# A change to a kernel

A Trainium2 kernel in Tile. Each change is traced through the code before it is run; then its result is given, and at the end why.

## The inputs

From the reference program:

~~~python
D_MODEL = 1024
BATCH = 1
SEQ = 1024
DEPTH = 1
MIX_WIDTH = D_MODEL
CONV_CH = MIX_WIDTH // 2
RWKV_CH = MIX_WIDTH - CONV_CH
RWKV_HEAD = 64
RWKV_HEADS = RWKV_CH // RWKV_HEAD
CONV_WIDTH = 31
LORA_W = 64
LORA_A = 64
LORA_G = 128
RWKV_PROJ = 3 * RWKV_CH + LORA_W + LORA_A + LORA_G
IN_PROJ = 2 * CONV_CH + RWKV_PROJ
RWKV_SPLITS = [RWKV_CH, 2 * RWKV_CH, 3 * RWKV_CH, 3 * RWKV_CH + LORA_W, 3 * RWKV_CH + LORA_W + LORA_A]
PEER_HEADS = 8
PEER_NKEYS = 128
PEER_EXPERTS = PEER_NKEYS * PEER_NKEYS
PEER_DQ = 256
PEER_TOPK = 16
PEER_CHUNK = 128
RMS_EPS = 1e-6
LN_EPS = 1e-5
GN_EPS = 64e-5
kernel_name = 'hymba_conv_rwkv7_peer_adaln_block'
F32 = jnp.float32
_drawn_inputs = setup_inputs
def setup_inputs(seed: int = 0) -> dict:
    key = jax.random.key(seed)
    ks = iter(jax.random.split(key, 32))
    def nrm(shape, scale):
        return scale * jax.random.normal(next(ks), shape, jnp.float32)
    def gain(shape):
        return 1.0 + nrm(shape, 0.02)
    L = DEPTH
    return {
        'x': nrm((BATCH, SEQ, D_MODEL), 1.0),
        'c': nrm((BATCH, D_MODEL), 1.0),
        'ada_w': nrm((L, D_MODEL, 6 * D_MODEL), D_MODEL ** -0.5),
        'ada_b': nrm((L, 6 * D_MODEL), 0.02),
        'norm_mix_g': gain((L, D_MODEL)),
        'w_in': nrm((L, D_MODEL, IN_PROJ), D_MODEL ** -0.5),
        'conv_dw_w': nrm((L, CONV_WIDTH, CONV_CH), CONV_WIDTH ** -0.5),
        'conv_dw_b': nrm((L, CONV_CH), 0.02),
        'conv_ln_w': gain((L, CONV_CH)),
        'conv_ln_b': nrm((L, CONV_CH), 0.02),
        'rwkv_mu': jax.random.uniform(next(ks), (L, RWKV_PROJ), jnp.float32),
        'rwkv_w0': jax.random.uniform(next(ks), (L, RWKV_CH), jnp.float32, -6.0, 1.0),
        'rwkv_w2': nrm((L, LORA_W, RWKV_CH), 0.5 * LORA_W ** -0.5),
        'rwkv_a0': nrm((L, RWKV_CH), 0.1),
        'rwkv_a2': nrm((L, LORA_A, RWKV_CH), 0.5 * LORA_A ** -0.5),
        'rwkv_g2': nrm((L, LORA_G, RWKV_CH), LORA_G ** -0.5),
        'rwkv_k_k': 0.85 + nrm((L, RWKV_CH), 0.02),
        'rwkv_k_a': gain((L, RWKV_CH)),
        'rwkv_r_k': nrm((L, RWKV_HEADS, RWKV_HEAD), 0.1),
        'rwkv_gn_w': gain((L, RWKV_CH)),
        'rwkv_gn_b': nrm((L, RWKV_CH), 0.02),
        'w_out': nrm((L, MIX_WIDTH, D_MODEL), MIX_WIDTH ** -0.5),
        'norm_ffn_g': gain((L, D_MODEL)),
        'peer_w_q': nrm((L, D_MODEL, PEER_HEADS * PEER_DQ), D_MODEL ** -0.5),
        'peer_sub_keys': nrm((L, PEER_HEADS, 2, PEER_NKEYS, PEER_DQ // 2), (PEER_DQ // 2) ** -0.5),
        'peer_u': nrm((L, PEER_EXPERTS, D_MODEL), D_MODEL ** -0.5),
        'peer_v': nrm((L, PEER_EXPERTS, D_MODEL), (PEER_HEADS * PEER_TOPK) ** -0.5),
        'final_g': gain((D_MODEL,)),
    }
def setup_inputs(seed=0):
    import zlib
    import numpy as np
    out = dict(_drawn_inputs(seed))
    spreads = {}
    factors = {'ada_b': 3.018,
     'norm_mix_g': 5.505,
     'conv_dw_b': 64.0,
     'conv_ln_w': 64.0,
     'conv_ln_b': 64.0,
     'rwkv_w2': 18.248,
     'rwkv_a0': 5.381,
     'rwkv_k_k': 24.2,
     'rwkv_k_a': 3.486,
     'rwkv_gn_w': 64.0,
     'rwkv_gn_b': 64.0,
     'norm_ffn_g': 64.0,
     'final_g': 9.455,
     'peer_w_q': 3.251,
     'peer_sub_keys': 3.223,
     'peer_u': 3.934,
     'peer_v': 3.241}
    for name, (base, spread) in spreads.items():
        noise = np.random.default_rng([zlib.crc32(name.encode()), seed]).standard_normal(out[name].shape)
        drawn = base * np.exp(spread * noise) if base else spread * noise
        out[name] = __import__('jax').numpy.asarray(drawn.astype(out[name].dtype))
    for name, factor in factors.items():
        out[name] = (out[name] * factor).astype(out[name].dtype)
    return out
~~~

## The kernel

This version passes the check below. Parts that the changes do not touch are left out, as marked.

~~~python
import math
from contextlib import ExitStack
import concourse.bass as bass
import concourse.tile as tile
from concourse import mybir
from concourse.masks import make_identity
from concourse._compat import with_exitstack
F32 = mybir.dt.float32
F32R = mybir.dt.float32r
I32 = mybir.dt.int32
U32 = mybir.dt.uint32
AF = mybir.ActivationFunctionType
ALU = mybir.AluOpType
AX = mybir.AxisListType
PSUM = bass.MemoryType.PSUM
DRAM = bass.MemoryType.DRAM
T = 1024
D = 1024
KB = D // 128
TAPS = 31
C = 64
NH = 8
TOPK = 16
def _groups():
    out, ends, n = [], [], 0
    for lo, hi in ((0, TOPK // 2), (TOPK // 2, TOPK)):
        for a in range(hi):
            b0, b1 = lo // (a + 1), hi // (a + 1)
            if b0 == b1:
                continue
            if out and len(ends) == (lo > 0) and out[-1][2:] == [b0, b1 - b0] and out[-1][0] + out[-1][1] == a:
                out[-1][1] += 1
            else:
                out.append([a, 1, b0, b1 - b0])
            n += b1 - b0
        ends.append(n)
    return out, ends
GROUPS, (NCAND8, NCAND) = _groups()
RMS_EPS = 1e-6
LN_EPS = 1e-5
GN_EPS = 64e-5
NEG = -3.0e38
ESCALE = -math.exp(-0.5)
COLS = {}
_o = 0
for _n, _w in (("c", 8), ("g_mix", 8), ("g_ffn", 8), ("g_fin", 8), ("mu", 14), ("dw_b", 4), ("ln_w", 4),
               ("ln_b", 4), ("k_k", 4), ("k_a", 4), ("r_k", 4), ("gn_w", 4), ("gn_b", 4), ("a0", 4),
               ("dw_w", 4 * TAPS), ("ada_b", 48)):
    COLS[_n] = (_o, _w)
    _o += _w
NCOL = _o
MACROS = [128, 128, 256, 256, 256]
GATHER = (0, 3, 6, 7)
GE = 4
RUN_EXPERTS = True
BIAS = {('use', 'DVE'): 0.0, ('useg', 'POOL'): 0.0, ('a', 'PE'): 0.0}
DoneDict = dict
ORDER = 'blcdaghy'
ROWS, PSA, CONV = 3, 2, 'vvgg'
HG = (2, 8)
AHEAD = {('fetch', None): 1000, ('use', None): 1000, ('useg', None): 1000, ('b', None): 2500, ('d', None): 2000,
         ('g', None): 2000, ('h', None): 2000, ('c', None): 1500, ('taps', None): 300}
FIRST = {'a': 3000, 'b': 2000, 'l': 1500, 'c': 500, 'd': 1000}
LEAD = 'xs'
HU = 2
SHARE = 4
GVP, GAP = 1.5, 1.5
class Op:
    __slots__ = ("eng", "fn", "a", "k", "outs", "ins", "dur", "lag", "dma")
    def __init__(self, eng, fn, a, k, outs, ins, dur, lag, dma=0.0):
        self.eng, self.fn, self.a, self.k, self.outs, self.ins = eng, fn, a, k, outs, ins
        self.dur, self.lag, self.dma = dur, lag, dma
class Wait:
    __slots__ = ("cond",)
    def __init__(self, cond):
        self.cond = cond
def _free(ap):
    n = 1
    for s in list(ap.shape)[1:]:
        n *= int(s)
    return n
def _isap(x):
    return isinstance(x, bass.AP)
class Eng:
    def __init__(self, name, eng):
        self._n, self._e = name, eng
    def __getattr__(self, m):
        fn = getattr(self._e, m)
        n = self._n
        def make(*a, **k):
            aps = [x for x in a if _isap(x)] + [x for x in k.values() if _isap(x)]
            out = k.get("out", a[0] if a else None)
            outs = [out.name]
            if n == "PE":
                mov = a[2] if len(a) > 2 else k["in_"]
                cols = _free(mov)
                st = a[1]
                cols = max(cols, _free(st))
                if m == "transpose" or (int(st.shape[0]) <= 64 and _free(st) <= 64):
                    dur = cols * 0.85
                elif mov.dtype == F32:
                    dur = cols * 1.68
                else:
                    dur = max(cols * 0.422, 107)
                lag = 330
            elif n == "ACT":
                dur = _free(out) / 1.2 + 93 + 92 * sum(_free(x) == 1 for x in aps if x is not out)
                if any(x.space == PSUM for x in aps):
                    dur -= 44
                lag = 100
# ... lines 111 to 139 left out
class Issue:
# ... lines 141 to 148 left out
        self.by = {}
# ... lines 150 to 154 left out
    def tile(self, pool, shape, dt, name, tag, bufs):
        t = pool.tile(shape, dt, name=name, tag=tag, bufs=bufs)
        ring = self.rings.setdefault((id(pool), tag), [])
        if len(ring) >= bufs:
            old = ring.pop(0)
            self.wr[t.name] = self.ac.get(old, 0.0)
            self.by[t.name] = None
        ring.append(t.name)
        return t
    def start(self, op):
        s = self.free.get(op.eng, 0.0)
        for n in op.ins:
            if self.by.get(n) != op.eng:
                s = max(s, self.wr.get(n, 0.0))
        return s
# ... lines 170 to 236 left out
def block_kernel(ctx, tc, xT, cols, ada_w, w_in, w0, w2a2, g2, w_out, w_q, keysT, peer_uv, peer_uT, outT, dbg=None):
# ... lines 238 to 240 left out
    V, A, PE, G = Eng("DVE", nc.vector), Eng("ACT", nc.scalar), Eng("PE", nc.tensor), Eng("POOL", nc.gpsimd)
    def LD(out, in_):
        nb = _free(out) * 4 * int(out.shape[0])
        return Op("SP", nc.sync.dma_start, (out, in_), {}, [out.name], [in_.name, out.name], 60, 0, dma=nb / 360.0)
    def ST(out, in_):
        nb = _free(out) * 4 * int(out.shape[0])
        return Op("ACT", nc.scalar.dma_start, (out, in_), {}, [out.name], [in_.name, out.name], 60, 0, dma=nb / 360.0)
    def GA(out, src, idx):
        return Op("POOL", nc.gpsimd.indirect_dma_start, (),
                  dict(out=out, out_offset=None, in_=src, in_offset=bass.IndirectOffsetOnAxis(ap=idx, axis=0)),
                  [out.name], [idx.name, out.name], 1050, 0, dma=2920.0)
    const = ctx.enter_context(tc.tile_pool(name="const", bufs=1))
    gat = ctx.enter_context(tc.tile_pool(name="gat", bufs=1))
    dram = ctx.enter_context(tc.tile_pool(name="dram", bufs=1, space=DRAM))
    psumC = ctx.enter_context(tc.tile_pool(name="psumC", bufs=1, space=PSUM))
    sel = ctx.enter_context(tc.tile_pool(name="sel", bufs=1))
    first = ExitStack()
    const1 = first.enter_context(tc.tile_pool(name="const1", bufs=1))
    act = first.enter_context(tc.tile_pool(name="act", bufs=1))
    rw = first.enter_context(tc.tile_pool(name="rw", bufs=1))
    gts = first.enter_context(tc.tile_pool(name="gts", bufs=1))
    psum = first.enter_context(tc.tile_pool(name="psum", bufs=1, space=PSUM))
    psumD = first.enter_context(tc.tile_pool(name="psumD", bufs=1, space=PSUM))
    second = {}
    def tl(pool, shape, name, tag=None, bufs=1, dt=F32):
        return iss.tile(pool, shape, dt, name, tag or name, bufs)
    def pA():
        return tl(psum, [128, 512], "pA", bufs=PSA)
    def pB(shape=(128, 4, 128)):
        return tl(psum, list(shape), "pB", bufs=3)
    def pC():
        return tl(psumC, [128, 512], "pC", bufs=1)
    def pL():
        return tl(psum, [128, 512], "pL", bufs=1)
    def pD():
        return tl(psumD, [128, 512], "pD", bufs=1)
    def pO(n):
        return pC() if n % 2 else tl(second["psum"], [128, 512], "po", bufs=1)
    def dump(name, ap):
        if dbg is not None and name in dbg:
            nc.sync.dma_start(dbg[name], ap)
    NT = sum(MACROS) // 128
    GT_ = [i for i in range(NT) if i in GATHER]
    DT_ = [i for i in range(NT) if i not in GATHER]
    ND = len(DT_)
    NTD = 128 * ND
    WB = 4
    SB = 2
    XB = 3
    CB = {}
    done = DoneDict(x1=0, xblk=0, taps=0, s=0, sused=0, xs=0, yin=0, ymt=0, conv=0, B=0, ym=0, sel=0, ada=0, fetch=0, used=0, lock=0, G=0)
    def soonest(*ways):
        return min(ways, key=lambda w: iss.free.get(w[-2]._n, 0.0) + w[-1])[0]
    def lock():
        return Wait(lambda: not done["lock"])
    vec, gps = nc.vector, nc.gpsimd
    col = const.tile([128, NCOL], F32, name="col")
    nc.sync.dma_start(col, cols)
    def cv(name, i=0, n=None):
        o, w = COLS[name]
        return col[:, o + i:o + i + (w - i if n is None else n)]
    ident = const.tile([128, 128], F32, name="ident")
    make_identity(nc, ident)
    onesD = const.tile([128, 128], F32, name="onesD")
    vec.memset(onesD, 1.0 / D)
    onesC = const1.tile([128, 128], F32, name="onesC")
    vec.memset(onesC, 1.0 / 512)
    oneh = const1.tile([128, 128], F32, name="oneh")
# ... lines 309 to 311 left out
    oneh64 = const1.tile([128, 128], F32, name="oneh64")
    vec.tensor_scalar(oneh64, oneh, 1.0 / 64, None, op0=ALU.mult)
    def select(out, src, pattern, base, cm, op, fill=0.0):
        gps.affine_select(out=out, in_=src, pattern=pattern, base=base, channel_multiplier=cm,
                          compare_op=op, fill=fill)
    MID = C // 2 - 1
    tri = const1.tile([128, 2, 128], F32, name="tri")
    scr = iss.tile(gat, [128, 128], F32, "scr", "row", ROWS)
    scr2 = iss.tile(gat, [128, 128], F32, "scr2", "row", ROWS)
# ... lines 321 to 331 left out
    gmask = const1.tile([128, 2, C], F32, name="gmask")
# ... lines 333 to 339 left out
    idc = const1.tile([128, C], F32, name="idc")
    vec.tensor_copy(idc[0:64], ident[0:64, 0:64])
    vec.tensor_copy(idc[64:128], ident[64:128, 64:128])
    NLEV = int(math.log2(C))
    lmask = const1.tile([128, NLEV, C], I32, name="lmask")
    work = iss.tile(gat, [128, 4, C], I32, "work", "row", ROWS)
# ... lines 346 to 356 left out
    lmaskT = const1.tile([128, NLEV, C], I32, name="lmaskT")
# ... lines 358 to 364 left out
    iota = const.tile([128, 128], F32, name="iota")
    gps.iota(iota, pattern=[[1, 128]], base=0, channel_multiplier=0, allow_small_or_imprecise_dtypes=True)
    w0b = const1.tile([128, 512], F32, name="w0b")
    w2a2_sb = const1.tile([128, 512], F32, name="w2a2_sb")
    g2_sb = const1.tile([128, 512], F32, name="g2_sb")
    epsc = {}
    for i, e in enumerate((RMS_EPS, LN_EPS, GN_EPS)):
        epsc[e] = const.tile([128, 1], F32, name="eps%d" % i)
        vec.memset(epsc[e], e)
    onemu = const1.tile([128, 14], F32, name="onemu")
    vec.tensor_scalar(onemu, cv("mu"), -1.0, 1.0, op0=ALU.mult, op1=ALU.add)
    oneka = const1.tile([128, 4], F32, name="oneka")
# ... lines 377 to 379 left out
    sc_col = const1.tile([128, 8], F32, name="sc_col")
# ... lines 381 to 383 left out
    ones1 = const1.tile([128, 1], F32, name="ones1")
    vec.memset(ones1, 1.0)
    sc_bc = iss.tile(gat, [128, 8, 128], F32, "sc_bc", "u2", 1)
    vec.tensor_copy(sc_bc, sc_col.unsqueeze(2).to_broadcast([128, 8, 128]))
    modc = const.tile([128, 48], F32, name="modc")
    a_mix = const1.tile([128, 8], F32, name="a_mix")
    a_ffn = const.tile([128, 8], F32, name="a_ffn")
    SH1, SC1, GT1, SH2, SC2, GT2 = (modc[:, 8 * i:8 * i + 8] for i in range(6))
    carry = const1.tile([128, 14], F32, name="carry")
    vec.memset(carry, 0.0)
    halo = const1.tile([128, 4, TAPS - 1], F32, name="halo")
    vec.memset(halo, 0.0)
    S = const1.tile([128, 4, 64], F32, name="S")
    vec.memset(S, 0.0)
    def weights(src, wtag):
        wt = []
        for hf in range(2):
            wt.append(tl(act if wtag == "A" else sel, [128, 4, 128], "wt" + wtag, bufs=WB))
            yield LD(wt[hf], src[:, 4 * hf:4 * hf + 4])
        return lambda k: wt[k // 4][:, k % 4, :]
# ... lines 404 to 431 left out
    def rsqrt(out, t, x, eps):
        yield A.activation(out, x, AF.Abs_reciprocal_sqrt, bias=epsc[eps] if eps else 0.0)
        yield V.scalar_tensor_tensor(t, x, eps, out, op0=ALU.add, op1=ALU.mult)
        yield V.scalar_tensor_tensor(t, t, -0.5, out, op0=ALU.mult, op1=ALU.mult)
        yield V.scalar_tensor_tensor(out, t, 1.5, out, op0=ALU.add, op1=ALU.mult)
    def mods(x, acol, shcol, n, pool, tag, ps):
        yield from norm(x, n, pool, tag, ps)
        yield from affine(x, acol, shcol)
    def norm(x, n, pool, tag, ps, wide=None):
        if wide is not None:
            yield A.activation(wide, x, AF.Square)
        for k in range(KB):
            if wide is None:
                sq = tl(pool, [128, n], "sq" + tag)
                yield A.activation(sq, x[:, k, :], AF.Square)
            yield PE.matmul(ps[:, :n], onesD, sq if wide is None else wide[:, k, :], start=k == 0, stop=k == KB - 1)
        rs = tl(sel, [128, n], "rsC", tag="qT") if tag == "C" else tl(pool, [128, n], "rs" + tag)
        sq = tl(pool, [128, n], "sq" + tag)
        yield from rsqrt(rs, sq, ps[:, :n], RMS_EPS)
        kn = 1024 // n
        for k in range(0, KB, kn):
            yield V.tensor_tensor(x[:, k:k + kn, :], x[:, k:k + kn, :],
                                  rs.unsqueeze(1).to_broadcast([128, kn, n]), op=ALU.mult)
    def affine(x, acol, shcol):
        for k in range(KB):
            if shcol is not None:
                yield A.activation(x[:, k, :], x[:, k, :], AF.Identity, scale=acol[:, k:k + 1],
                                   bias=shcol[:, k:k + 1])
            else:
                yield A.activation(x[:, k, :], x[:, k, :], AF.Copy, scale=acol[:, k:k + 1])
    xT_v = xT.rearrange("(k p) t -> p k t", p=128)
    outT_v = outT.rearrange("(k p) t -> p k t", p=128)
    XS, YM, YIN, SC, SEL = {}, {}, {}, {}, {}
# ... lines 465 to 479 left out
        nt, i0 = n // 128, t0 // 128
# ... lines 481 to 490 left out
        def proj(b):
            wt = yield from weights(w_in[b], "A")
            ps = pA()
            for k in range(KB):
                yield PE.matmul(ps[:, :n], wt(k), u[:, k, :], start=k == 0, stop=k == KB - 1)
            return ps[:, :n]
# ... lines 497 to 520 left out
    def stream_l():
        t0 = 0
        for n in MACROS:
            yield from macro_l(t0, n)
            t0 += n
    def macro_l(t0, n):
        nt, i0 = n // 128, t0 // 128
# ... lines 528 to 531 left out
        yield Wait(lambda: done["taps"] == 4 * (t0 // 128) + 4 * nt)
        rs = tl(act, [128, 256], "rsL")[:, :n]
        ps = pL()[:, :n]
        for c in range(4):
            yield PE.matmul(ps, onesC, cb[:, c, :], start=c == 0, stop=c == 3)
        yield A.copy(rs, ps)
        yield V.tensor_tensor(cb, cb, rs.unsqueeze(1).to_broadcast([128, 4, n]), op=ALU.subtract)
        ps = pL()[:, :n]
        for c in range(4):
# ... lines 541 to 543 left out
        sq = tl(act, [128, 256], "sqL")[:, :n]
        yield from rsqrt(rs, sq, ps, LN_EPS)
        yield V.tensor_tensor(cb, cb, rs.unsqueeze(1).to_broadcast([128, 4, n]), op=ALU.mult)
        yield Wait(lambda: done["ymt"] >= i0 + nt)
        for c in range(4):
# ... lines 549 to 556 left out
    def taps_pe(yin, o, c, n):
        ps = pL()[:, :n]
        for j in range(TAPS):
            if j % 2 == 0:
                dg = tl(act, [128, 2, 128], "dg", tag=("sqL", "rsL")[j // 2 % 2])
            yield A.activation(dg[:, j % 2, :], ident, AF.Copy, scale=cv("dw_w", c * TAPS + j, 1))
            if j % 2 or j == TAPS - 1:
                for q in range(j - j % 2, j + 1):
                    yield PE.matmul(ps, dg[:, q % 2, :], yin[:, c, q:q + n], start=q == 0, stop=q == TAPS - 1)
        yield A.activation(o, ps, AF.Identity, bias=cv("dw_b", c, 1))
    def taps_pool(yin, o, c, n):
        yield A.activation(o, yin[:, c, 0:n], AF.Identity, scale=cv("dw_w", c * TAPS, 1), bias=cv("dw_b", c, 1))
        for j in range(1, TAPS):
            t = tl(act, [128, 256], "tap", bufs=2)[:, :n]
            yield A.activation(t, yin[:, c, j:j + n], AF.Copy, scale=cv("dw_w", c * TAPS + j, 1))
            yield G.tensor_tensor(o, o, t, op=ALU.add)
    def taps_dve(yin, o, c, n):
        yield V.tensor_scalar(o, yin[:, c, 0:n], cv("dw_w", c * TAPS, 1), cv("dw_b", c, 1),
                              op0=ALU.mult, op1=ALU.add)
        for j in range(1, TAPS):
            yield V.scalar_tensor_tensor(o, yin[:, c, j:j + n], cv("dw_w", c * TAPS + j, 1), o,
                                         op0=ALU.mult, op1=ALU.add)
    def stream_taps(kind):
        t0 = 0
        for n in MACROS:
            yield Wait(lambda: t0 in CB)
            for c in range(4):
                if CONV[c] == kind:
                    yin, cb = CB[t0]
                    yield from dict(p=taps_pe, g=taps_pool, v=taps_dve)[kind](yin, cb[:, c, :], c, n)
                    done["taps"] += n // 128
            t0 += n
    def stream_y():
        for i in range(NT):
            yield Wait(lambda: done["ym"] >= i - 2)
            YM[i] = tl(act, [128, 8, 128], "ym", bufs=3)
            done["ymt"] = i + 1
    def stream_b():
        for i in range(NT):
            yield from rwkv_tile(i)
            done["B"] = i + 1
    def rt(name, tag=None, shape=(128, 4, 128)):
        return tl(rw, list(shape), name, tag=tag)
    def have(i, n):
        m = sum(1 for k in range(len(MACROS)) if sum(MACROS[:k + 1]) <= 128 * i)
        return lambda: done["xblk"] >= sum(MACROS[:m]) // 128 * 14 + MACROS[m] // 128 * n
    def rwkv_tile(i):
# ... lines 604 to 612 left out
        yield V.tensor_tensor(z, pz, w0b, op=ALU.add)
# ... lines 614 to 616 left out
        yield A.activation(z, z, AF.Tanh, scale=0.5)
        yield V.tensor_scalar(z, z, 0.5, 0.5, op0=ALU.mult, op1=ALU.add)
# ... lines 619 to 621 left out
        P = rt("P", "P")
# ... lines 623 to 646 left out
        yield PE.matmul(pn, oneh, t1, start=True, stop=True)
# ... lines 648 to 657 left out
        yield A.activation(gs, gl, AF.Tanh, scale=0.5)
        yield V.tensor_scalar(gs, gs, 0.5, 0.5, op0=ALU.mult, op1=ALU.add)
        AR = rt("AR", shape=(128, 4, 2, 128))
        BK = rt("BK", shape=(128, 4, 2, 2, C))
        yield V.scalar_tensor_tensor(AR[:, :, 0, :], kk, -1.0, Px, op0=ALU.mult, op1=ALU.mult)
        yield V.tensor_mul(AR[:, :, 1, :], r, P)
        yield V.scalar_tensor_tensor(kk, a, 1.0, kk, op0=ALU.add, op1=ALU.mult)
# ... lines 665 to 668 left out
        MT = rt("MT", "z", (128, NH, C))
        L = rt("L", shape=(128, NH, C))
        GR = rt("GR", shape=(128, 2, NH, C))
# ... lines 672 to 688 left out
        UV = [rt("UV%d" % c, ("Pn", "Px")[c], (128, NH, 64)) for c in range(2)]
# ... lines 690 to 725 left out
        def some():
            for op in extra:
                if op is None:
                    return
                yield op
# ... lines 731 to 733 left out
        TT = rt("TT", shape=(128, NH, C))
        yield A.copy(TT, idc.unsqueeze(1).to_broadcast([128, NH, C]))
        def both(k, p, pT):
            yield V.copy_predicated(Tc, lmask[:, k:k + 1, :].to_broadcast([128, NH, C]), p)
            yield V.copy_predicated(TT, lmaskT[:, k:k + 1, :].to_broadcast([128, NH, C]), pT)
# ... lines 739 to 771 left out
        WT = rt("WT", "k2")
# ... lines 773 to 808 left out
        yield PE.matmul(pm, oneh64, y, start=True, stop=True)
# ... lines 810 to 813 left out
        yield PE.matmul(pv, oneh64, sq, start=True, stop=True)
        rs = rt("yrs", "kk")
        yield from rsqrt(rs, sq, pv, GN_EPS)
        pg = pB()
        for p in range(4):
            yield PE.matmul(pg[:, p, :], g2_sb[:, p * 128:(p + 1) * 128], gs, start=True, stop=True)
        yield V.tensor_mul(y, y, rs)
        for p in range(4):
            yield V.scalar_tensor_tensor(y[:, p, :], y[:, p, :], cv("gn_w", p, 1), bon[:, p, :],
# ... lines 823 to 827 left out
    def stream_c():
        yield Wait(lambda: done["yin"])
        yield from ada_dve(range(4, 12), "C", pC, (sel, [128, 512], "adarow", "qT"))
        yield V.scalar_tensor_tensor(a_ffn, SC2, 1.0, cv("g_ffn"), op0=ALU.add, op1=ALU.mult)
        done["ada"] = 1
        t0 = 0
        for n in MACROS:
            yield from macro_c(t0, n)
            t0 += n
    def macro_c(t0, n):
        nt, i0 = n // 128, t0 // 128
        u2 = tl(sel, [128, 8, 256], "uC")[:, :, :n]
# ... lines 840 to 866 left out
        st = []
        for i in range(nt):
            dump("x1%d" % (t0 + 128 * i), u2[:, :, i * 128:(i + 1) * 128])
            s = dict(x1d=tl(dram, [128, 8, 128], "x1d", bufs=NT))
            if i0 + i in GT_:
                s["u2d"] = tl(dram, [128, 1024], "u2d", bufs=NT)
            yield LD(s["x1d"], u2[:, :, i * 128:(i + 1) * 128])
            st.append(s)
        wide = tl(gat, [128, 2, 8, 128], "sqw2", tag="row", bufs=ROWS)[:, 0] if not t0 and n == 128 else None
        yield from norm(u2, n, sel, "C", pC(), wide)
        yield from affine(u2, a_ffn, SH2)
# ... lines 878 to 884 left out
                        yield LD(u2T[:, :, m:m + 128], u2[:, :, i * 128:(i + 1) * 128])
                        continue
                    for q in range(2):
                        ps = pC()
                        for k in range(4):
                            yield PE.transpose(ps[:, k * 128:(k + 1) * 128], u2[:, q * 4 + k, i * 128:(i + 1) * 128], ident)
                        uh = tl(sel, [128, 512], "uh", tag="qT")
                        yield A.copy(uh, ps)
                        yield LD(st[i]["u2d"][:, q * 512:(q + 1) * 512], uh)
                    st[i]["put"] = 1
            kt = tl(sel, [128, 2, 128], "kt")
            yield LD(kt, keysT[h])
            qT = tl(sel, [128, 2, 256], "qT")
            for j in range(2):
                wt = yield from weights(w_q[2 * h + j], "C")
                ps = pC()[:, :n]
                for k in range(KB):
                    yield PE.matmul(ps, wt(k), u2[:, k, :], start=k == 0, stop=k == KB - 1)
                yield A.copy(qT[:, j, :n], ps)
            for i in range(nt):
                ps = pC()
                for j in range(2):
                    yield PE.matmul(ps[:, j * 128:(j + 1) * 128], qT[:, j, i * 128:(i + 1) * 128], kt[:, j, :],
                                    start=True, stop=True)
                yield Wait(lambda: done["sused"] >= done["s"] - 1)
                s = SC[done["s"]] = tl(sel, [128, 2, 128], "s", bufs=2)
                yield A.copy(s, ps[:, 0:256].rearrange("p (j n) -> p j n", j=2))
                done["s"] += 1
    def stream_d():
        t0 = 0
        for n in MACROS:
            nt, i0 = n // 128, t0 // 128
            t0 += n
            yield Wait(lambda: i0 + nt - 1 in SEL)
            st = [SEL[i0 + i] for i in range(nt)]
            for s in st:
                s.update(sv=tl(sel, [128, NH, 2, TOPK], "sv", bufs=2),
                         si=tl(sel, [128, NH, 2, TOPK], "si", bufs=2, dt=U32))
            hg = HG[min(i0, len(HG) - 1)]
            for h0 in range(0, NH, hg):
                for h in range(h0, h0 + hg):
                    for i in range(nt):
                        k = done["sused"]
                        yield Wait(lambda: done["s"] > k)
                        s = SC.pop(k)
                        for j in range(2):
                            yield from top16(s[:, j, :], st[i]["sv"][:, h, j, :], st[i]["si"][:, h, j, :], 128, 128)
                        done["sused"] += 1
                for i in range(nt):
                    yield from select_experts(st[i], i0 + i, h0, hg)
            for i in range(nt):
                yield from selected(st[i], i0 + i)
                done["sel"] = i0 + i + 1
    def top16(src, vals, idxs, n8, n):
        yield V.max(vals[:, 0:8], src[:, 0:n8])
        yield V.max_index(idxs[:, 0:8], vals[:, 0:8], src[:, 0:n8])
        yield V.match_replace(src[:, 0:n8], vals[:, 0:8], src[:, 0:n8], NEG)
        yield V.max(vals[:, 8:16], src[:, 0:n])
        yield V.max_index(idxs[:, 8:16], vals[:, 8:16], src[:, 0:n])
    def select_experts(st, i, h0, hg):
        hs = slice(h0, h0 + hg)
        sv, si = st["sv"][:, hs], st["si"][:, hs]
        sf = tl(sel, [128, NH, 2, TOPK], "sf", tag="oh", bufs=2)[:, 0:hg]
        yield G.tensor_scalar(sf[:, :, 0, :], si[:, :, 0, :], 128.0, None, op0=ALU.mult)
        yield G.tensor_copy(sf[:, :, 1, :], si[:, :, 1, :])
        cand = tl(sel, [128, NH, NCAND], "cand")
        cidx = tl(sel, [128, NH, NCAND], "cidx")
        for eng, dst, src in ((V, cand, sv), (G, cidx, sf)):
            o = 0
            for a, na, b, nb in GROUPS:
                yield eng.tensor_tensor(dst[:, 0:hg, o:o + na * nb].rearrange("p h (a b) -> p h a b", b=nb),
                                        src[:, :, 0, a:a + na].unsqueeze(3).to_broadcast([128, hg, na, nb]),
                                        src[:, :, 1, b:b + nb].unsqueeze(2).to_broadcast([128, hg, na, nb]),
                                        op=ALU.add)
                o += na * nb
        best = tl(sel, [128, NH, TOPK], "best")
        pos = tl(sel, [128, NH, TOPK], "pos", dt=U32)
        pf = tl(sel, [128, NH, TOPK], "pf")
        ohs = []
        def lookup(h):
            yield G.tensor_copy(pf[:, h, :], pos[:, h, :])
            for q in range(2):
                ks = slice(8 * q, 8 * q + 8)
                nc_ = (NCAND8, NCAND)[q]
                oh = tl(sel, [128, 8, NCAND], "oh", bufs=2)[:, :, 0:nc_]
                yield V.tensor_tensor(oh, pf[:, h, ks].unsqueeze(2).to_broadcast([128, 8, nc_]),
                                      iota[:, 0:nc_].unsqueeze(1).to_broadcast([128, 8, nc_]), op=ALU.is_equal)
                yield G.tensor_tensor(oh, oh, cidx[:, h:h + 1, 0:nc_].to_broadcast([128, 8, nc_]), op=ALU.mult)
                ohs.append((pf[:, h, ks], oh))
        def looked_up():
            while ohs:
                o, oh = ohs.pop(0)
                yield V.tensor_reduce(o, oh, axis=AX.X, op=ALU.add)
        for h in range(hg):
            yield from top16(cand[:, h, :], best[:, h, :], pos[:, h, :], NCAND8, NCAND)
            yield from looked_up()
            yield from lookup(h)
        yield from looked_up()
        pool, nb = (gat, 3) if i in GT_ else (sel, 1)
        if not h0:
            if i in GT_ and RUN_EXPERTS:
                yield Wait(lambda: done["used"] >= 128 * (GT_.index(i) - 2))
            st["gate"] = tl(pool, [128, NH, TOPK], "gate", bufs=nb)
            st["idx"] = [tl(pool, [128, 2, TOPK], "idx%d" % q, bufs=nb, dt=I32) for q in range(4)]
            st["n"] = 0
        for h in range(0, hg, 2):
            yield G.tensor_copy(st["idx"][(h0 + h) // 2], pf[:, h:h + 2, :])
            st["n"] = 16 * (h0 + h + 2)
        gate = st["gate"][:, hs]
        best = best[:, 0:hg]
        yield V.tensor_tensor(gate, best, best[:, :, 0:1].to_broadcast([128, hg, TOPK]), op=ALU.subtract)
        yield A.activation(gate, gate, AF.Exp)
        gsum = tl(sel, [128, NH, 1], "gsum")[:, 0:hg]
        yield V.tensor_reduce(gsum, gate, axis=AX.X, op=ALU.add)
        yield V.reciprocal(gsum, gsum)
        yield V.tensor_tensor(gate, gate, gsum.to_broadcast([128, hg, TOPK]), op=ALU.mult)
        st["gates"] = 16 * (h0 + hg)
    def selected(st, i):
        for q in range(4):
            dump("idx%d_%d" % (128 * i, q), st["idx"][q])
        dump("gate%d" % (128 * i), st["gate"])
        if i in GT_:
            return
        gate = st["gate"]
        yield Wait(lambda: done["G"] >= DT_.index(i) - SB + 1)
        st["selT"] = tl(gts, [128, 3, 128], "selT", bufs=SB)
        ia = tl(sel, [128, 2, 128], "ia", tag="oh", bufs=2, dt=I32)
        for q in range(4):
            idx = st["idx"][q].rearrange("p h k -> p (h k)")
            qs = slice(32 * q, 32 * q + 32)
            yield V.tensor_scalar(ia[:, 0, qs], idx, 7, None, op0=ALU.arith_shift_right)
            yield V.tensor_scalar(ia[:, 1, qs], idx, 127, None, op0=ALU.bitwise_and)
        fa = tl(sel, [128, 2, 128], "fa", tag="oh", bufs=2)
        yield G.tensor_copy(fa, ia)
        yield lock()
        done["lock"] = 1
        ps = pD()
        for j in range(2):
            yield PE.transpose(ps[:, j * 128:(j + 1) * 128], fa[:, j, :], ident)
        yield PE.transpose(ps[:, 256:384], gate.rearrange("p h k -> p (h k)"), ident)
        yield A.copy(st["selT"], ps[:, 0:384].rearrange("p (j t) -> p j t", j=3))
        done["lock"] = 0
    ONE = []
    none = dict(made=[0, 0], used=[0, 0])
    def stream_g():
        for m, i in enumerate(DT_):
            yield Wait(lambda: done["sel"] > i)
            selT = SEL[i]["selT"]
            for ch in range(8):
                late = int(done["yin"] == NT)
                qs = 4 if late else 2
                for t in range(16 * ch, 16 * ch + 16, qs):
                    yield Wait(lambda: none["used"][late] >= none["made"][late] - 1)
                    none["made"][late] += 1
# ... lines 1039 to 1060 left out
    def gates_at(half, e0, e1, n):
        w = 4 * ND * 16
        return Gd[half, :, e0 * w:e1 * w].rearrange("p (g c a) -> p g c a", c=4 * ND, a=16 * n)
    def gates_of(c):
        half, c = divmod(c, 4 * ND)
        for e0, e1, n in ((0, 128, 8),) if not half else ((0, 4, 4), (4, 124, 8), (124, 128, 4)):
            yield gates_at(half, e0, e1, n)[:, :, c, :], e0, e1
    def stream_h():
        for m in range(ND):
            for ch in range(8):
                late = done["yin"] == NT
                if late and ch % 2:
                    stg = tl(act, [128, 128, 16], "stg2", tag="uA")
                else:
                    stg = tl(gts, [128, 128, 16], "stg")
                for q0 in range(0, 16, 4):
# ... lines 1077 to 1089 left out
                    if not late:
                        done["lock"] = 0
                for out, i0, i1 in gates_of(m * 8 + ch):
                    yield ST(out, stg[:, i0:i1, :].rearrange("p (g i) t -> p g (i t)", g=int(out.shape[1])))
    ROW, DOT, USED, U2, UP, X1, FIN = {}, {}, set(), {}, {}, {}, set()
    ENDS = []
    claim = dict(over=0)
    OWN = {}
    def stream_fetch():
        ring = []
        def place():
            return Wait(lambda: len(ring) < ROWS or ring[-ROWS]())
        for m, i in enumerate(GT_):
            for j in range(128):
                n = m * 128 + j
                yield place()
                yield Wait(lambda: i in SEL and SEL[i].get("n", 0) > j)
                ROW[n] = tl(gat, [128, 2048], "row", bufs=ROWS)
                OWN[n] = int(not claim["over"] and n * SHARE % 16 < SHARE)
                ring.append(lambda n=n: n in USED)
                yield GA(ROW[n], peer_uv, SEL[i]["idx"][j // 32][:, j // 16 % 2, j % 16:j % 16 + 1])
                done["fetch"] = n + 1
            if not second:
                yield place()
                X1[m] = tl(gat, [128, 2, 8, 128], "x1", tag="row", bufs=ROWS)
                ring.append(lambda m=m: m in FIN)
                yield LD(X1[m][:, 0], SEL[i]["x1d"])
            done["x1"] = m + 1
    def stream_use():
        for m, i in enumerate(GT_):
            yield Wait(lambda: done["fetch"] > m * 128 and SEL[i].get("put"))
            U2[m] = tl(gat, [128, 1024], "u2")
            yield LD(U2[m], SEL[i]["u2d"])
            for n in range(m * 128, (m + 1) * 128):
# ... lines 1124 to 1126 left out
                if second and m not in UP:
                    UP[m] = tl(second["psum"], [128, 1024], "up")
                    yield A.copy(UP[m], U2[m])
                hj = tl(gat, [128, 1], "hj", bufs=2 * ROWS)
                row = ROW[n][:, 0:1024]
                yield V.tensor_tensor_reduce(row, row, UP.get(m, U2[m]), 1.0, 0.0, ALU.mult, ALU.add, hj)
                DOT[n] = hj
            yield Wait(lambda: all(OWN[n] != 1 for n in range(m * 128, (m + 1) * 128)))
    def stream_useg():
        for n in range(128 * len(GT_)):
            yield Wait(lambda: done["fetch"] > n and n // 128 in U2)
            if not OWN[n]:
                continue
            hj = tl(gat, [128, 1], "hj", bufs=2 * ROWS)
            row = ROW[n][:, 0:1024]
            yield G.tensor_tensor(row, row, U2[n // 128], op=ALU.mult)
            yield A.activation(row, row, AF.Copy, accum_out=hj)
            DOT[n] = hj
            OWN[n] = 2
    def stream_add():
        for m, i in enumerate(GT_):
            acc = None
            for j in range(128):
# ... lines 1150 to 1158 left out
                if acc is None or inp != acc[1]:
                    acc = (tl(second["psum"], [128, 1024], "ap") if inp else second["acc"]() if second and m % 2 else tl(gat, [128, 1024], "acc"), inp)
                if j:
                    yield V.scalar_tensor_tensor(acc[0], row, hj, old[0], op0=ALU.mult, op1=ALU.add)
# ... lines 1163 to 1170 left out
    def tile_end():
# ... lines 1172 to 1191 left out
        for k in range(8):
            yield PE.matmul(ps[:, 0:128], onesD, sq[:, k, :], start=k == 0, stop=k == KB - 1)
        rs = tl(gat, [128, 128], "rsD")
        yield from rsqrt(rs, sq[:, 0, :], ps[:, 0:128], RMS_EPS)
        if not late:
            done["lock"] = 0
        for k in range(8):
            yield V.scalar_tensor_tensor(x1[:, k, :], x1[:, k, :], cv("g_fin", k, 1), rs, op0=ALU.mult, op1=ALU.mult)
            if k % 4 == 3:
                yield LD(outT_v[:, k - 3:k + 1, 128 * i:128 * i + 128], x1[:, k - 3:k + 1])
        FIN.add(m)
    Gd = u2T = None
    if ND:
        Gd = tl(dram, [2, 128, 4 * ND * 2048], "Gd")
        u2T = tl(dram, [128, 8, NTD], "u2T")
    by = dict(b=stream_b, d=stream_d, c=stream_c, a=stream_a, l=stream_l, y=stream_y, g=stream_g, h=stream_h)
    st = {k: by[k]() for k in ORDER if RUN_EXPERTS or k not in "gh"}
    iss.ahead = {(st[k], e): v for (k, e), v in AHEAD.items() if k in st}
    iss.chain = {st[k]: v for k, v in dict(a=lambda: not done["yin"], b=lambda: not done["B"], l=lambda: not done["conv"],
                                           c=lambda: done["s"] < MACROS[0] // 16, d=lambda: not done["sel"]).items()}
    iss.lead = {st["a"]: lambda: not done[LEAD]}
    iss.behind = {st["c"]: lambda: not done["ada"]}
    iss.first = {st[k]: k for k in st}
    iss.bias = {(st[k], e): v for (k, e), v in BIAS.items() if k in st}
    experts = []
    if RUN_EXPERTS:
        experts = [stream_fetch(), stream_add(), stream_use(), stream_useg()]
        iss.ahead.update({(e, k[1]): v for k, v in AHEAD.items() for e, n in zip(experts, ("fetch", "add", "use", "useg")) if n == k[0]})
        iss.bias.update({(experts[1], "DVE"): BIAS["use", "DVE"], (experts[2], "DVE"): BIAS["use", "DVE"], (experts[3], "POOL"): BIAS["useg", "POOL"]})
    taps = [stream_taps(k) for k in "pgv" if k in CONV]
    iss.ahead.update({(t, k[1]): v for k, v in AHEAD.items() for t in taps if k[0] == "taps"})
    i = ORDER.index("l")
    prefix = [st[k] for k in ORDER[:i] if k in st] + taps + [st[k] for k in ORDER[i:] if k in st]
    if not ND or not RUN_EXPERTS:
        iss.go(prefix + experts)
        first.close()
        return
    early = [st[k] for k in "abylgh"] + taps
    iss.go(prefix + experts, until=lambda: all(u in iss.over for u in early) and done["ym"] == NT and not done["lock"])
    claim["over"] = 1
    first.close()
    dn = second["sbuf"] = ctx.enter_context(tc.tile_pool(name="dn", bufs=1))
    psum2 = second["psum"] = ctx.enter_context(tc.tile_pool(name="psum2", bufs=1, space=PSUM))
    NE = 128
    NO = NE // GE * 8
    d = dict(W=0, V=0, H=0, P=0, M=0, C=0, O=0, S=0)
    W_, V_, C_, PH, PO, GT = {}, {}, {}, {}, {}, {}
    HC = 4 * ND
    kinds = dict(gt=([128, HC * 8 * 16], 3, F32), accT=([128, 8, NTD], 1, F32), uh2=([128, 8, NTD], 1, F32R),
                 acc=([128, 1024], 1, F32), v=([128, GE, 256], 2, F32), ul2=([128, 8, NTD], 1, F32R),
                 w=([128, 8, 128], 2, F32), wh=([128, 8, 128], 2, F32R), wl=([128, 8, 128], 2, F32R),
                 vh=([128, GE, 128], 2, F32R), vl=([128, GE, 128], 2, F32R), ch=([128, NTD], GE, F32R),
                 cl=([128, NTD], GE, F32R), rsf=([128, NTD], 1, F32))
    new = {tag: tl(dn, shape, tag, bufs=bufs, dt=dt) for tag, (shape, bufs, dt) in kinds.items()}
    def dt_(tag):
        if tag in new:
            return new.pop(tag)
        shape, bufs, dt = kinds[tag]
        return tl(dn, shape, tag, bufs=bufs, dt=dt)
    second["acc"] = lambda: dt_("acc")
    accT, uh, ul = dt_("accT"), dt_("uh2"), dt_("ul2")
    def stream_du():
        for k in range(KB):
            yield LD(accT[:, k, :], u2T[:, k, :])
            yield A.copy(uh[:, k, :], accT[:, k, :])
            yield V.tensor_tensor(ul[:, k, :], accT[:, k, :], uh[:, k, :], op=ALU.subtract)
        d["U"] = 1
        for e in range(NE):
            w = dt_("w")
            yield LD(w, peer_uT[e])
            yield Wait(lambda: d["H"] >= e - 1)
            wh = dt_("wh")
            wl = dt_("wl")
            yield A.copy(wh, w)
            yield G.tensor_tensor(wl, w, wh, op=ALU.subtract)
            W_[e] = (wh, wl)
            d["W"] = e + 1
    def stream_dv():
        pv = peer_uv[:, 1024:2048].rearrange("(g j e) (q f) -> g q e j f", j=GE, e=128, q=4)
        for n in range(NO):
            if n % 2 == 0:
                v2 = dt_("v")
                yield LD(v2, pv[n // 8, n % 8 // 2])
            v = v2[:, :, n % 2 * 128:n % 2 * 128 + 128]
            yield Wait(lambda: d["O"] >= n - 1)
            vh = dt_("vh")
            vl = dt_("vl")
            yield A.copy(vh, v)
            yield G.tensor_tensor(vl, v, vh, op=ALU.subtract)
            V_[n] = (vh, vl)
            d["V"] = n + 1
    def stream_mm():
        for n in range(NE + 1):
            if n < NE:
                yield Wait(lambda: d["W"] > n and d["P"] >= n - 1)
                wh, wl = W_.pop(n)
                PH[n] = ps = tl(psum2, [128, 512], "ph", bufs=2)[:, :NTD]
                m = 0
                for a, b in ((wh, uh), (wl, uh), (wh, ul)):
                    for k in range(KB):
                        yield PE.matmul(ps, a[:, k, :], b[:, k, :], start=m == 0, stop=m == 3 * KB - 1)
                        m += 1
                d["H"] = n + 1
            if n % GE == 0 and n:
                yield Wait(lambda: d["C"] >= n)
                for o in range(8 * (n // GE - 1), 8 * (n // GE)):
                    yield Wait(lambda: d["V"] > o and d["S"] >= o - 1)
                    vh, vl = V_.pop(o)
                    PO[o] = ps = pO(o)[:, :NTD]
                    m = 0
                    for j in range(GE):
                        ch, cl = C_[n - GE + j]
                        for a, b in ((vh, ch), (vl, ch), (vh, cl)):
                            yield PE.matmul(ps, a[:, j, :], b, start=m == 0, stop=m == 3 * GE - 1)
                            m += 1
                    d["O"] = o + 1
    def stream_dg():
        hc = 4 * ND
        for m in range(NE // 4 + 1):
            half = 1 - m % 2
            e0, e1 = max(4 * (m - 1), 0), min(4 * (m + 1), NE)
            yield Wait(lambda: d["M"] >= 4 * (m - 2))
            gt = dt_("gt")[:, 0:hc * 16 * (e1 - e0)]
            gt = gt.rearrange("p (c j t) -> p c j t", c=hc, t=16)
            yield LD(gt.rearrange("p c j t -> p (c j t)"), gates_at(half, e0, e1, e1 - e0)[:, 0].rearrange("p c a -> p (c a)"))
            for e in range(e0, e1):
                GT[e, half] = gt[:, :, e - e0, :]
            d["G"] = m + 1
    def stream_post():
        for e in range(NE):
            yield Wait(lambda: d["H"] > e and (e, 0) in GT and (e, 1) in GT)
            h = PH.pop(e)
            yield A.activation(h, h, AF.Gelu)
            h4 = h.rearrange("p (c t) -> p c t", t=16)
            for half in range(2):
                hs = slice(half * 4 * ND, (half + 1) * 4 * ND)
                yield V.tensor_tensor(h4[:, hs], h4[:, hs], GT.pop((e, half)), op=ALU.mult)
            d["M"] = e + 1
            yield Wait(lambda: d["O"] >= 8 * (e // GE))
            ch = dt_("ch")
            cl = dt_("cl")
            yield A.copy(ch, h)
            yield V.tensor_tensor(cl, h, ch, op=ALU.subtract)
            C_[e] = (ch, cl)
            d["P"] = d["C"] = e + 1
    def stream_end():
        left = [m for m in range(len(GT_)) if m not in X1]
        for n, m in enumerate(left):
            yield Wait(lambda: ENDS and st["c"] in iss.over and d["H"] >= NE - 28 * (len(left) - 1 - n))
            yield from tile_end()
    def stream_sum():
        x1, ps, sq = None, None, None
        runs = []
        for m, i in enumerate(DT_):
            if m and DT_[m - 1] == i - 1:
                runs[-1][2] += 128
            else:
                runs.append([m * 128, i * 128, 128])
        for n in range(NO):
            kk = n % 8
            if n == NO - 8:
                yield Wait(lambda: d["W"] == NE)
                x1 = [tl(dn, [128, 2, NTD], "x1f", tag=("w", "wh")[q // 2], bufs=2) for q in range(4)]
                for q in range(4):
                    for m, i in enumerate(DT_):
                        yield LD(x1[q][:, :, m * 128:m * 128 + 128], SEL[i]["x1d"][:, 2 * q:2 * q + 2, :])
            yield Wait(lambda: d["O"] > n)
            if n < 8:
                yield V.tensor_copy(accT[:, kk, :], PO.pop(n))
            elif n < NO - 8:
                yield V.tensor_tensor(accT[:, kk, :], accT[:, kk, :], PO.pop(n), op=ALU.add)
            else:
                xk = x1[kk // 2][:, kk % 2, :]
                yield V.tensor_tensor(accT[:, kk, :], accT[:, kk, :], PO.pop(n), op=ALU.add)
                yield V.scalar_tensor_tensor(xk, accT[:, kk, :], GT2[:, kk:kk + 1], xk, op0=ALU.mult, op1=ALU.add)
                if not kk:
                    ps = tl(psum2, [128, 512], "ph", bufs=2)[:, :NTD]
                sq = accT[:, kk, :]
                yield A.activation(sq, xk, AF.Square)
                yield PE.matmul(ps, onesD, sq, start=kk == 0, stop=kk == KB - 1)
            d["S"] = n + 1
        rs = dt_("rsf")
        yield from rsqrt(rs, accT[:, 0, :], ps, RMS_EPS)
        for kk in range(8):
            xk = x1[kk // 2][:, kk % 2, :]
            if kk % 8 in (2, 5):
                yield A.activation(xk, xk, AF.Copy, scale=cv("g_fin", kk, 1))
                yield G.tensor_tensor(xk, xk, rs, op=ALU.mult)
            else:
                yield V.scalar_tensor_tensor(xk, xk, cv("g_fin", kk, 1), rs, op0=ALU.mult, op1=ALU.mult)
            for m, t, w in runs:
                yield LD(outT_v[:, kk, t:t + w], xk[:, m:m + w])
    iss.go(experts + [st["d"], st["c"], stream_mm(), stream_post(), stream_sum(), stream_du(), stream_dg(), stream_dv(), stream_end()])
_ARGS = ["xT", "cols", "ada_w", "w_in", "w0", "w2a2", "g2", "w_out", "w_q", "keysT", "peer_uv", "peer_uT"]
def layout(inputs):
    import numpy as np
    f = {k: np.asarray(v) for k, v in inputs.items()}
    def colv(a, n):
        return a.reshape(n, 128).T
    order = [8 + i for i in range(14)]
    for i in range(4):
        order += [i, 4 + i]
    def blocks(w):
        return w.reshape(8, 128, -1, 128).transpose(2, 1, 0, 3)
    dww = f["conv_dw_w"][0].T.reshape(4, 128, TAPS).transpose(1, 0, 2).reshape(128, 4 * TAPS)
    parts = {
        "c": colv(f["c"][0], 8), "g_mix": colv(f["norm_mix_g"][0], 8), "g_ffn": colv(f["norm_ffn_g"][0], 8),
        "g_fin": colv(f["final_g"], 8), "mu": colv(f["rwkv_mu"][0], 14), "dw_b": colv(f["conv_dw_b"][0], 4),
        "ln_w": colv(f["conv_ln_w"][0], 4), "ln_b": colv(f["conv_ln_b"][0], 4), "k_k": colv(f["rwkv_k_k"][0], 4),
        "k_a": colv(f["rwkv_k_a"][0], 4), "r_k": colv(f["rwkv_r_k"][0], 4), "gn_w": colv(f["rwkv_gn_w"][0], 4),
        "gn_b": colv(f["rwkv_gn_b"][0], 4), "a0": colv(f["rwkv_a0"][0], 4), "dw_w": dww,
        "ada_b": colv(f["ada_b"][0], 48),
    }
    d = {
        "xT": f["x"][0].T,
        "cols": np.concatenate([parts[n] for n in COLS], axis=1),
        "ada_w": f["ada_w"][0].reshape(8, 128, 12, 512).transpose(2, 1, 0, 3),
        "w_in": blocks(f["w_in"][0])[order],
        "w0": f["rwkv_w0"],
        "w2a2": np.concatenate([f["rwkv_w2"][0], f["rwkv_a2"][0]], axis=0),
        "g2": f["rwkv_g2"][0],
        "w_out": blocks(f["w_out"][0]),
        "w_q": blocks(f["peer_w_q"][0]),
        "keysT": f["peer_sub_keys"][0].transpose(0, 3, 1, 2),
        "peer_uv": np.concatenate([f["peer_u"][0], f["peer_v"][0]], axis=1),
        "peer_uT": f["peer_u"][0].reshape(128, 128, 8, 128).transpose(0, 3, 2, 1),
    }
    return {k: np.ascontiguousarray(d[k]) for k in _ARGS}
def kernel(**inputs):
    import numpy as _np
    import concourse.bacc as _bacc
    from concourse.bass_utils import run_bass_kernel_spmd as _run
    nc = _bacc.Bacc("TRN2", target_bir_lowering=False, num_devices=1)
    arrays, args = {}, []
    for name, a in layout(inputs).items():
        arrays[f"in_{name}_dram"] = a
        args.append(nc.dram_tensor(f"in_{name}_dram", a.shape, mybir.dt.from_np(a.dtype), kind="ExternalInput").ap())
    args.append(nc.dram_tensor("out_0_dram", (D, T), F32, kind="ExternalOutput").ap())
# ... lines 1430 to 1434 left out
~~~

## The check

Each version is built for the chip and then run in the instruction-level simulator with its race detector on. The run must end, and the outputs must be finite and agree with the reference within bounds. A version can fail by a data race, a semaphore race, a deadlock, NaN or inf, wrong values, a read of memory that it has not written, or a refusal by the build. The simulator fills memory that was never written with NaN and refuses most reads of bytes that still belong to an earlier tile. Tile gives a tile its slot at its first write; tiles of one tag take their slots in the order in which the code first writes them, while other ready work may be reordered; a deadlock over slots is found when the kernel is built.

## Change 1, to the kernel above

~~~diff
--- before.py
+++ after.py
@@ -57,7 +57,7 @@
 DoneDict = dict
 ORDER = 'blcdaghy'
 ROWS, PSA, CONV = 3, 2, 'vvgg'
-HG = (2, 8)
+HG = (2, 4)
 AHEAD = {('fetch', None): 1000, ('use', None): 1000, ('useg', None): 1000, ('b', None): 2500, ('d', None): 2000,
          ('g', None): 2000, ('h', None): 2000, ('c', None): 1500, ('taps', None): 300}
 FIRST = {'a': 3000, 'b': 2000, 'l': 1500, 'c': 500, 'd': 1000}
@@ -932,9 +932,9 @@
                         done["sused"] += 1
                 for i in range(nt):
                     yield from select_experts(st[i], i0 + i, h0, hg)
-            for i in range(nt):
-                yield from selected(st[i], i0 + i)
-                done["sel"] = i0 + i + 1
+                    if h0 + hg == NH:
+                        yield from selected(st[i], i0 + i)
+                        done["sel"] = i0 + i + 1
     def top16(src, vals, idxs, n8, n):
         yield V.max(vals[:, 0:8], src[:, 0:n8])
         yield V.max_index(idxs[:, 0:8], vals[:, 0:8], src[:, 0:n8])
~~~

### Trace

1. Inventory.
   - Hunk 1: `HG = (2, 4)`. `hg` for macros with `i0 >= 1` goes from 8 to 4. It touches the `sel` tags `oh`, `cand`, `cidx`, `best`, `pos`, `pf`, `gsum`, plus `gate` and `idx0..3` (SBUF, shapes unchanged).
   - Hunk 2: `selected` and `done["sel"]` move into the per-tile loop under `h0 + hg == NH`. It touches `ia`/`fa` (tag `oh`), `selT`, the `pD()` bank and `done["lock"]`.

2. Loop shape. `MACROS` gives (i0, nt) = (0,1), (1,1), (2,2), (4,2), (6,2). `HG[min(i0, 1)]` gives hg 2, then 4 for the rest. With hg=4, h0 takes 0 and 4; 4+4=8=NH, so `selected` runs once per tile. At i0=0, h0 is 0,2,4,6 and 6+2=8, again once. No tile misses it.

3. Do the slices fit? `sv[:, hs]` covers heads 0-3 and then 4-7. Local buffers use 0:4 of NH=8. `st["idx"][(h0 + h) // 2]` gives 0,1 and then 2,3, each with `pf[:, h:h+2]`. `gate = st["gate"][:, hs]` covers both halves. `st["n"]` reaches 64 and then 128. Every index and gate byte is written before a complete reader needs it, so the arithmetic closes.

4. Does the `s` handshake still balance? Per chunk, `sused` rises by 4*nt, in the same (head, tile) order as `macro_c` produces. The total per macro stays 8*nt. With `s` bufs=2 and `sused >= s - 1`, nothing changes in the count.

5. Do single-tile macros hold up? At tile 0 the code is chunked as before. At tile 1 (DT), h0=0 allocates `gate`/`idx` in `sel`, h0=4 fills the rest, and `selected` reads them. No other tile of those tags comes between the two halves. This closes.

6. Macro i0=2: tile 2 is in DT_, tile 3 in `GATHER`. `pool, nb = (gat, 3) if i in GT_ else (sel, 1)` puts the two in different pools. Chunk order 2a, 3a, 2b, `selected(2)`, 3b does not make them share a slot. This closes.

7. Macro i0=4: tiles 4 and 5 are both DT, so both use `sel` with nb=1. Order of code: select(4,h0=0), select(5,h0=0), select(4,h0=4), selected(4), select(5,h0=4), selected(5). Is one slot enough?
   - `if not h0:` allocates idx0 of tile 4 in the first call and idx0 of tile 5 in the second, in one slot.
   - `yield G.tensor_copy(st["idx"][(h0 + h) // 2], pf[:, h:h + 2, :])` for tile 5 is a first write and needs the release of tile 4's idx0.
   - That release needs all accessors, including `yield V.tensor_scalar(ia[:, 0, qs], idx, 7, ...)` in selected(4).

8. Can selected(4) run ahead? In the old order it could. Tile 4 already had all eight heads, and its remaining ops needed only `oh` slots of `sel`, whose earlier users did not depend on the second idx. Now `ia` has tag `oh`, and its first write comes after the `oh` tiles of select(4,h0=4), since tiles of a tag are first written in code order. Those `oh` tiles are compares of `pf[:, h, ks]`, so they need the `pf` of select(4,h0=4).

9. `pf = tl(sel, [128, NH, TOPK], "pf")` has bufs=1. The `pf` of (4,h0=4) needs the release of the `pf` of (5,h0=0), which needs that tile's `G.tensor_copy` into its idx0. The ring: idx0(5) write → release of idx0(4) → selected(4) reading into `ia` → `oh` tiles of (4,h0=4) → `pf`(4,h0=4) → release of `pf`(5,h0=0) → idx0(5) write. Reordering ready work cannot break it, because each link is data or a slot.

10. `gate` gives a second ring: gate(5) waits for gate(4), which still has a write from `best`(4,h0=4). `best` is bufs=1 and held by `best`(5,h0=0), which is read by the gate(5) subtraction.

11. Macro i0=6: tiles 6 and 7 are GT, nb=3. `done["used"] >= 128 * (GT_.index(i) - 2)` asks for 0 and 128. Tile 0's rows can supply the latter, and tile 0's selection is complete. Slots for 3, 6, 7 suffice. The body of `stream_fetch` that is printed fits this.

12. Does the moved `selected` create a lock or G problem? selected(4) waits for `done["G"] >= 1`, selected(5) for 2. These are the same thresholds, and the lock is taken and cleared within the call. Parts of `stream_g` and `stream_h` are left out; nothing printed turns this bad.

13. Weighing. Indices, counts and the other macros hold. The slot cycle at tiles 4 and 5 follows from bufs=1 and code order on every schedule, and is met at build, before any value is computed. The forecast is a deadlock over slots found by the build.

Verdict before the run: it deadlocks (chance of passing: 4 in 100).

### Result

The version deadlocked.

~~~text
DeadlockException: Deadlock detected!
Tile gate_14986 (needed by I-14997, InstTensorTensor from kernel.py::180) is waiting for a slot of tag 'gate' (without tag= or offset=, a tile's tag is its name) of pool 'sel' (bufs=1); all of that tag's slots are held by gate_14177.
Tile idx0_14987 (needed by I-14994, InstTensorCopy from kernel.py::180) is waiting for a slot of tag 'idx0' (without tag= or offset=, a tile's tag is its name) of pool 'sel' (bufs=1); all of that tag's slots are held by idx0_14178.
Tile idx1_14988 (needed by I-14996, InstTensorCopy from kernel.py::180) is waiting for a slot of tag 'idx1' (without tag= or offset=, a tile's tag is its name) of pool 'sel' (bufs=1); all of that tag's slots are held by idx1_14179.
Tile x1_26598 (needed by I-26599, InstDMACopy from kernel.py::180) is waiting for a slot of tag 'uC' of pool 'sel' (bufs=1); all of that tag's slots are held by uC_15375.
Tile best_15430 (needed by I-15458, InstMax from kernel.py::180) is waiting for a slot of tag 'best' (without tag= or offset=, a tile's tag is its name) of pool 'sel' (bufs=1); all of that tag's slots are held by best_14334.
Tile cand_15719 (needed by I-15735, InstTensorTensor from kernel.py::180) is waiting for a slot of tag 'cand' (without tag= or offset=, a tile's tag is its name) of pool 'sel' (bufs=1); all of that tag's slots are held by cand_15406.
Tile sv_16245 (needed by I-16449, InstMax from kernel.py::180) is waiting for a slot of tag 'sv' (without tag= or offset=, a tile's tag is its name) of pool 'sel' (bufs=2); all of that tag's slots are held by sv_12845, sv_16243.
Tile kt_16943 (needed by I-16944, InstDMACopy from kernel.py::180) is waiting for a slot of tag 'kt' (without tag= or offset=, a tile's tag is its name) of pool 'sel' (bufs=1); all of that tag's slots are held by kt_16773.
[cut]
~~~

## Trying a fix

Steps 7, 9 and 10 found this: gate_14986, idx0_14987 and idx1_14988 are tile 5's, held off by tile 4's 14177 to 14179; best_15430 behind best_14334 closes the ring. The message is cut. Interleaving needs two `sel` slots; four-head scratch pays for them.

~~~diff
--- before.py
+++ after.py
@@ -948,6 +948,6 @@
         yield G.tensor_scalar(sf[:, :, 0, :], si[:, :, 0, :], 128.0, None, op0=ALU.mult)
         yield G.tensor_copy(sf[:, :, 1, :], si[:, :, 1, :])
-        cand = tl(sel, [128, NH, NCAND], "cand")
-        cidx = tl(sel, [128, NH, NCAND], "cidx")
+        cand = tl(sel, [128, max(HG), NCAND], "cand")
+        cidx = tl(sel, [128, max(HG), NCAND], "cidx")
         for eng, dst, src in ((V, cand, sv), (G, cidx, sf)):
             o = 0
@@ -958,7 +958,7 @@
                                         op=ALU.add)
                 o += na * nb
-        best = tl(sel, [128, NH, TOPK], "best")
-        pos = tl(sel, [128, NH, TOPK], "pos", dt=U32)
-        pf = tl(sel, [128, NH, TOPK], "pf")
+        best = tl(sel, [128, max(HG), TOPK], "best")
+        pos = tl(sel, [128, max(HG), TOPK], "pos", dt=U32)
+        pf = tl(sel, [128, max(HG), TOPK], "pf")
         ohs = []
         def lookup(h):
@@ -981,5 +981,5 @@
             yield from lookup(h)
         yield from looked_up()
-        pool, nb = (gat, 3) if i in GT_ else (sel, 1)
+        pool, nb = (gat, 3) if i in GT_ else (sel, 2)
         if not h0:
             if i in GT_ and RUN_EXPERTS:
~~~

Tile 5 can now write `gate` and `idx0` to `idx3` while tile 4 keeps its own, so `pf` and `best` are released in code order. The second slots cost 1024 bytes per partition; halving `best`, `pos` and `pf` alone returns 768, and `cand` and `cidx` return more. All scratch indices stay below `hg`, at most 4. The remaining risk is a later wait in left-out lines, which weighs little. Chance of passing: 88 in 100.

The patched version passed the check.

The pass confirms that second slots for `gate` and `idx0` to `idx3`, together with four-head scratch, let the version build and agree with the reference in the simulator; the patched version was not run on a chip. It cures the fault and keeps the whole change, with no added wait. It spends a second `sel` slot on each of those five tags; the scratch follows `max(HG)`, so larger groups would enlarge it again. The need for the smaller scratch is not proven.

## Why change 1 failed

By the check's text, a one-slot tag gives its slot to the next tile at that tile's first write, and tiles of one tag are first written in code order. With `HG` at 8 one round held all eight heads, so tile 4's `gate` and index writes all preceded tile 5's in the code, and the later reads in `selected` waited on tile 5 only for `oh` slots, which are released without tile 5's `gate` or `idx` tiles.

On a chip. The build stops while the instructions are being ordered, so no program exists and nothing reaches a chip.

The trace in hindsight. The forecast was right. Steps 7 to 10 decided it, and their conclusion holds: one slot for two tiles, and rings back through `pf` and `best`. In step 8 not every `oh` tile is a compare: `sf` has that tag too, but the compares are first written after it, so the link stands. The message prints the ring of step 10; the `pf` and `oh` ring of step 9 fits the code, but the part of the message that is shown does not name it.

Step 11 rests on `done["used"]`, which no printed line raises, and step 12 touches left-out lines of `stream_g` and `stream_h`. The patched version keeps the moved `selected` and the four-head groups and passes, which settles those doubts for this check.

To carry over. When a per-tile loop is split into rounds that visit several tiles before returning to the first, count the tiles of each tag that live across a round. A tag with fewer slots than that deadlocks if the first tile's remaining uses wait on scratch that the second tile cannot release before it gets its own slot of the tag.
